# A change to a kernel

A Trainium2 kernel in Tile for eight cores. Each change is traced through the code before it is run; then its result is given, and at the end why.

## The inputs

From the reference program:

~~~python
D_MODEL = 1024
BATCH = 1
SEQ = 512
DEPTH = 1
D_MIX = D_MODEL
D_A = D_MIX // 2
D_B = D_MIX - D_A
HEAD_DIM = 64
H_A = D_A // HEAD_DIM
H_B = D_B // HEAD_DIM
N_KV = 2
GQA = H_B // N_KV
D_KV = N_KV * HEAD_DIM
CHUNK = 128
CMP_BLOCK = 32
CMP_STRIDE = 16
CMP_HIDDEN = 256
SEL_BLOCK = 64
N_SELECT = 16
WINDOW = 512
Q_BLOCK = 128
N_GATES = 3
D_IN = 2 * D_A + D_B + 6 * D_KV + N_GATES * H_B
D_FF = int(math.ceil(8 * D_MODEL / 3 / 256)) * 256
EPS = 1e-6
NEG = -1e30
FORCE = 1e4
kernel_name = "hybrid_gmlp_nsa_parallel_heads"
_first_inputs = setup_float32
_narrow_inputs = setup_float32
~~~

The reference program's inputs, by name, type and shape, before any split over the cores:

~~~text
x: bfloat16 [1, 512, 1024]
norm_mix_w: bfloat16 [1, 1024]
w_in: bfloat16 [1, 1024, 2328]
gmlp_norm_w: bfloat16 [1, 512]
gmlp_ws: bfloat16 [1, 8, 128, 128]
gmlp_bs: bfloat16 [1, 8, 128]
cmp_pos_k: bfloat16 [1, 32, 64]
cmp_pos_v: bfloat16 [1, 32, 64]
cmp_k_w1: bfloat16 [1, 2048, 256]
cmp_k_w2: bfloat16 [1, 256, 64]
cmp_v_w1: bfloat16 [1, 2048, 256]
cmp_v_w2: bfloat16 [1, 256, 64]
gate_b: bfloat16 [1, 24]
out_norm_a_w: bfloat16 [1, 512]
out_norm_b_w: bfloat16 [1, 512]
w_o: bfloat16 [1, 1024, 1024]
norm_ffn_w: bfloat16 [1, 1024]
w_gate: bfloat16 [1, 1024, 2816]
w_up: bfloat16 [1, 1024, 2816]
w_down: bfloat16 [1, 2816, 1024]
final_norm_w: bfloat16 [1024]
~~~

## The kernel

This version passes the check below. Parts that the changes do not touch are left out, as marked.

~~~python
import ml_dtypes
import numpy as np
from concourse import mybir
import concourse.bass as bass
from concourse.libnrt import PhysicalAddress, get_dma_mask_from_physical, logical_to_physical_core_id
BF = mybir.dt.bfloat16
FP = mybir.dt.float16
F32 = mybir.dt.float32
I32 = mybir.dt.int32
ACT = mybir.ActivationFunctionType
ALU = mybir.AluOpType
AX = mybir.AxisListType
ET = mybir.EngineType
NEG = -1e30
EPS = 1e-6
GROUPS = [list(range(8))]
GC = 0.044715
GS = 0.7978845608028654
def input_shard_spec():
    all3 = ("core_a", "core_b", "hbm")
    quad = ("core_b", "hbm")
    return {
        "gmlp_norm_w": (None, all3),
        "gmlp_ws": (None, all3, None, None),
        "gmlp_bs": (None, all3, None),
        "out_norm_a_w": (None, all3),
        "out_norm_b_w": (None, all3),
        "cmp_k_w1": (None, quad, None),
        "cmp_v_w1": (None, quad, None),
        "w_gate": (None, None, all3),
        "w_up": (None, None, all3),
        "w_down": (None, all3, None),
    }
def constants():
    p = np.arange(128)[:, None]
    q = np.arange(128)[None, :]
    table = np.zeros((8, 10), np.float32)
    for r in range(8):
        table[r, r] = 1.0
        table[r, 8 + r // 4] = 1.0
    cb = np.zeros((128, 1150), np.float32)
    cb[:, 0:128] = np.where(q <= p, 0.0, NEG)
    cb[:, 128:256] = np.where(p <= q, 0.0, NEG)
    cb[:, 256:384] = np.where(p <= q, 1.0, 0.0)
    cb[0:64, 384] = 1.0
    cb[64:128, 385] = 1.0
    n = np.arange(31)[None, None, :]
    t = p[:, :, None] + 128 * np.arange(4)[None, :, None]
    cb[:, 386:510] = np.where(16 * n + 31 <= t, 0.0, NEG).reshape(128, 124)
    tt = np.arange(512)[None, :]
    cb[:, 510:1022] = np.where((p < 31) & (16 * p + 31 <= tt), 0.0, NEG)
    cb[:, 1022:1086] = (p % 64 == np.arange(64)[None, :])
    m = np.arange(32)[None, :]
    for b in range(2):
        cb[:, 1086 + 32 * b:1118 + 32 * b] = (m // 16 == b) & (p % 16 == m % 16)
    cf = np.zeros((128, 128), np.float32)
    cf[:, 0:128] = (p % 32 == q % 32)
    bf = ml_dtypes.bfloat16
    return table, cb.astype(bf), cf
def kernel(tc, ins, outs):
    with tc.manual_schedule(engines={ET.PE, ET.Activation, ET.DVE, ET.Pool, ET.SP}):
        body(tc, ins, outs)
def body(tc, ins, outs):
    nc = tc.nc
    out = outs[0]
    pe, ve, sc, gp, sy = nc.tensor, nc.vector, nc.scalar, nc.gpsimd, nc.sync
    table, cb_np, cf_np = constants()
    table_d = nc.inline_tensor(table, name="core_table")
    cb_d = nc.inline_tensor(cb_np, name="const_bf")
    cf_d = nc.inline_tensor(cf_np, name="const_f32")
    sbuf = tc.sbuf_pool(name="sbuf", bufs=1)
    with sbuf as pool:
        def T(shape, dt, name):
            return pool.tile(shape, dt, name=name)
        ident = T([128, 128], BF, "ident")
        gp.memset(ident[:], 0.0)
        gp.affine_select(out=ident[:], in_=ident[:], pattern=[[-1, 128]], compare_op=ALU.not_equal, fill=1.0, base=0, channel_multiplier=1)
        ones = T([128, 128], BF, "ones")
        gp.memset(ones[:], 1.0)
        epst = T([128, 1], F32, "epst")
        ve.memset(epst[:], EPS)
        junk1 = T([128, 1], F32, "junk1")
        def preload(fn):
            sc.activation(junk1[:], epst[:], fn)
        preload(ACT.Sqrt)
        x_sb = T([128, 4, 1024], BF, "x_sb")
        xr = ins["x"][0].rearrange("(b p) c -> p b c", p=128)
        win = ins["w_in"][0].rearrange("(k p) c -> p k c", p=128)
        W = T([128, 8, 8, 64], BF, "W")
        wug = T([128, 8, 67], BF, "wug")
        wgt = T([128, 8, 24], BF, "wgt")
        wgm = T([128, 8, 24], F32, "wgm")
        gbm = T([128, 24], F32, "gbm")
        wgs = T([128, 8, 3], F32, "wgs")
        gb3 = T([128, 3], F32, "gb3")
        gb12 = T([128, 4, 3], F32, "gb12")
        nrow = T([8, 128], BF, "nrow")
        w1 = T([128, 8, 256], BF, "w1")
        crow = T([128, 128], BF, "crow")
        gp.memset(crow[:], 0.0)
        cb = T([128, 1150], BF, "cb")
        wz = T([128, 512], BF, "wz")
        ve.memset(wz[:], 0.0)
        sy.dma_start(out=nrow[:], in_=ins["norm_mix_w"][0].rearrange("(k p) -> k p", p=128))
        for b in range(4):
            sy.dma_start(out=x_sb[:, b], in_=xr[:, b])
        pid = sy.partition_id()
        grp = pid // 4
        jq = pid % 4
        vpid = ve.partition_id()
        vj = vpid % 4
        def load_kv(slot, i):
            c0 = 1536 + 128 * i
            sy.dma_start(out=W[:, :, slot, :], in_=win[:, :, c0:c0 + 128].rearrange("p k (g c) -> p k g c", g=2)[
                :, :, bass.ds(grp, 1), :].rearrange("p k g c -> p k (g c)"))
        def load_head(t, c0):
            sy.dma_start(out=t, in_=win[:, :, c0:c0 + 512].rearrange("p k (g c) -> p k g c", g=8)[
                :, :, bass.ds(pid, 1), :].rearrange("p k g c -> p k (g c)"))
        load_kv(4, 0)
        load_kv(5, 1)
        sy.dma_start(out=crow[32:40, 0:64], in_=ins["cmp_pos_k"][0, bass.ds(jq * 8, 8), :])
        sy.dma_start(out=crow[32:40, 64:128], in_=ins["cmp_pos_v"][0, bass.ds(jq * 8, 8), :])
        load_kv(0, 2)
        load_kv(1, 4)
        load_head(W[:, :, 2, :], 1024)
        load_head(W[:, :, 3, :], 512)
        for i, nm in enumerate(("cmp_k_w1", "cmp_v_w1")):
            sy.dma_start(out=w1[i * 64:(i + 1) * 64], in_=ins[nm][0].rearrange("(q d) h -> d q h", d=64))
        load_kv(6, 3)
        load_kv(7, 5)
        sy.dma_start(out=cb[:, 0:384], in_=cb_d[:, 0:384])
        oh = T([128, 10], F32, "oh")
        sy.dma_start(out=oh[:], in_=table_d[bass.ds(pid, 1), :].partition_broadcast(128).rearrange("p o c -> p (o c)"))
        load_head(wug[:, :, 0:64], 0)
        sy.dma_start(out=wgt[:], in_=win[:, :, 2304:2328])
        sy.dma_start(out=cb[:, 384:1150], in_=cb_d[:, 384:1150])
        wo = T([128, 8, 1024], BF, "wo")
        xown = T([128, 512], BF, "xown")
        wg = T([128, 8, 352], BF, "wg")
        wu = T([128, 8, 352], BF, "wu")
        wd = T([128, 3, 1024], BF, "wd")
        def load_wo(q, half):
            return sy.dma_start(out=wo[half * 64:(half + 1) * 64, 2 * q:2 * q + 2, :],
                                in_=ins["w_o"][0, half * 512 + q * 128: half * 512 + (q + 1) * 128, :].rearrange("(r p) c -> p r c", p=64))
        def behind(load, trigger):
            tc.add_manual_dep(load.ins, trigger.ins.name, mybir.DependencyInfo(mybir.DependencyClass.Sync, mybir.DependencyReason.DATA), reason="bulk loads behind the exchange")
        def load_rest(part, trigger):
            if part == 0:
                behind(load_wo(0, 0), trigger)
                for n in range(1, 7):
                    load_wo(n // 2, n % 2)
            elif part == 1:
                behind(load_wo(3, 1), trigger)
                for h in range(2):
                    sy.dma_start(out=xown[h * 64:(h + 1) * 64, :], in_=ins["x"][0, bass.ds(pid * 64, 64), h * 512:(h + 1) * 512])
                for (t, nm) in ((wg, "w_gate"), (wu, "w_up")):
                    src = ins[nm][0].rearrange("(k p) c -> p k c", p=128)
                    for q in range(2):
                        sy.dma_start(out=t[:, 4 * q:4 * q + 4, :], in_=src[:, 4 * q:4 * q + 4, :])
            else:
                for m in range(3):
                    rows = 128 if m < 2 else 96
                    d = sy.dma_start(out=wd[0:rows, m, :], in_=ins["w_down"][0, m * 128:m * 128 + rows, :])
                    if m == 0:
                        behind(d, trigger)
        gp.dma_start(out=crow[0:1, 0:64], in_=ins["out_norm_a_w"][0:1, :])
        gp.dma_start(out=crow[0:1, 64:128], in_=ins["out_norm_b_w"][0:1, :])
        gp.dma_start(out=crow[8:16, :], in_=ins["norm_ffn_w"][0].rearrange("(k p) -> k p", p=128))
        gp.dma_start(out=crow[16:17, :], in_=ins["gmlp_bs"][0])
        identh = T([128, 128], FP, "identh")
        gp.tensor_copy(identh[:], ident[:])
        vse = T([128, 4, 2, 65], FP, "vse")
        gp.memset(vse[:].rearrange("p b i c -> p (b i c)"), 1.0)
        Q = T([128, 2, 512], FP, "Q")
        gp.memset(Q[:].rearrange("p i c -> p (i c)"), 0.0)
        w2 = T([128, 2, 2, 64], BF, "w2")
        gp.dma_start(out=w2[:, :, 0, :], in_=ins["cmp_k_w2"][0].rearrange("(f p) d -> p f d", p=128))
        gp.dma_start(out=w2[:, :, 1, :], in_=ins["cmp_v_w2"][0].rearrange("(f p) d -> p f d", p=128))
        ws_sb = T([128, 128], BF, "ws_sb")
        gp.dma_start(out=ws_sb[:], in_=ins["gmlp_ws"][0, 0])
        gb24 = T([128, 24], BF, "gb24")
        gp.dma_start(out=gb24[:], in_=ins["gate_b"][0:1, :].partition_broadcast(128).rearrange("p o c -> p (o c)"))
        nvw = T([128, 64], BF, "nvw")
        gp.dma_start(out=nvw[:], in_=ins["gmlp_norm_w"][0:1, :].partition_broadcast(128).rearrange("p o c -> p (o c)"))
        vce = T([128, 65], FP, "vce")
        gp.memset(vce[:, 0:64], 0.0)
        gp.memset(vce[:, 64:65], 1.0)
        kcT = T([128, 128], FP, "kcT")
        gp.memset(kcT[:], 0.0)
        hid = T([128, 4, 128], FP, "hid")
        gp.memset(hid[:].rearrange("p a n -> p (a n)"), 0.0)
        rowv = T([128, 1], F32, "rowv")
        gp.memset(rowv[:], 0.0)
        gp.affine_select(out=rowv[:], in_=rowv[:], pattern=[[1, 1]], compare_op=ALU.is_ge, fill=NEG, base=-31, channel_multiplier=1)
        cf = T([128, 128], F32, "cf")
        gp.dma_start(out=cf[:], in_=cf_d[:, :])
        cmask, cmaskT, tmask = cb[:, 0:128], cb[:, 128:256], cb[:, 256:384]
        blk2 = cb[:, 384:386]
        cm4 = cb[:, 386:510]
        cm4T = cb[:, 510:1022]
        sel64 = cb[:, 1022:1086]
        selb = cb[:, 1086:1150]
        pair32 = cf[:]
        gident = T([128, 2, 128], FP, "gident")
        fnw = T([128, 256], BF, "fnw")
        ssx = T([128, 4], F32, "ssx")
        sq_junk = T([128, 1024], BF, "sq_junk")
        sq_junk2 = T([128, 1024], BF, "sq_junk2")
        xT = T([128, 8, 512], FP, "xT")
        rsq = T([128, 4], F32, "rsq")
        rstd = T([128, 4], F32, "rstd")
        rstdh = T([128, 4], FP, "rstdh")
        hrstd = T([128, 4], F32, "hrstd")
        rbc = T([128, 512], F32, "rbc")
        nmw32 = T([128, 8], F32, "nmw32")
        qv = T([128, 512], FP, "qv")
        ccol = T([128, 40], F32, "ccol")
# ... lines 218 to 243 left out
        with tc.psum_pool(name="ps1", bufs=1, reuse_waits="tile") as ps1:
            def B(i, shape, dt=F32):
                return ps1.tile(shape, dt, name=f"b{i}")
            tA = [B(0, [128, 4, 256], BF), B(1, [128, 4, 256], BF)]
            tB = [B(6, [128, 4, 256], BF), B(7, [128, 4, 256], BF)]
            def xpose(b):
                t = (tA, tB)[b // 2]
                for k in range(8):
                    pe.transpose(t[k // 4][:, k % 4, (b % 2) * 128:(b % 2) * 128 + 128], x_sb[:, b, k * 128:(k + 1) * 128], ident[:])
            def xcopy(s, ks, e):
                t = (tA, tB)[s]
                for k in ks:
                    o = xT[:, k, s * 256:(s + 1) * 256]
                    if e is ve:
                        ve.tensor_scalar(o, t[k // 4][:, k % 4, :], nmw32[:, k:k + 1], None, ALU.mult)
                    else:
                        sc.activation(o, t[k // 4][:, k % 4, :], ACT.Copy, scale=nmw32[:, k:k + 1])
            def square(b, e):
                if e is ve:
                    ve.tensor_tensor_reduce(sq_junk2[:], x_sb[:, b, :], x_sb[:, b, :], 1.0, 0.0, ALU.mult, ALU.add, ssx[:, b:b + 1])
                else:
                    sc.activation(sq_junk[:], x_sb[:, b, :], ACT.Square, accum_out=ssx[:, b:b + 1])
            def warm(n, tag):
                wt = B(tag, [128, 512])
                for _ in range(n):
                    pe.matmul(wt[:], lhsT=wz[:, 0:128], rhs=wz[:], start=True, stop=True)
            warm(5, 5)
            tn = B(4, [128, 8], BF)
# ... lines 272 to 276 left out
            def pair(k, i):
                return W[:, k, 2 * i:2 * i + 2, :].rearrange("p i c -> p (i c)")
            def feat(dst, i, s, n=256, ks=range(8)):
                for k in ks:
                    pe.matmul(dst[:, s * 256:s * 256 + n], lhsT=pair(k, i), rhs=xT[:, k, s * 256:s * 256 + n],
                              start=k == 0 and s == 0, stop=k == 7, skip_group_check=True)
            xpose(0)
            square(0, sc)
            xpose(1)
            square(1, ve)
            xcopy(0, range(4), ve)
            xcopy(0, range(4, 8), sc)
            xpose(2)
            xpose(3)
            feat(kc, 2, 0)
            xcopy(1, range(4), ve)
            xcopy(1, range(4, 8), sc)
            feat(kc, 2, 1)
            square(2, ve)
            square(3, sc)
            tcn = B(0, [128, 128], BF)
            pe.transpose(tcn[:], crow[:], ident[:])
# ... lines 299 to 330 left out
            with tc.collective(replica_groups=GROUPS, shared_outs=[part_all[:]], sems=1, stream="e0") as cc:
                (recv,) = cc.sems
                inc = cc.remote_dma_broadcast_einops(part_all[:], part[:].rearrange("p a b n -> p (a b n)"), remote_sem=recv, repeat="R p f -> S p R f")
                sent = cc.last_trigger
                cc.wait_inc(recv, inc, acquire=[part_all[:]])
            load_rest(0, sent)
            for g in range(2):
# ... lines 338 to 356 left out
            O = {}
            ofirst = [True, True]
            def scores(tq, between=None):
                n = 128 * (tq + 1)
                ts = slice(tq * 128, n)
                for br in range(2):
                    S = B(br, [128, 512])
                    pe.matmul(S[:, 0:n], lhsT=Q[:, br, ts], rhs=ksw[:, 0:n], start=True, stop=False, skip_group_check=True)
                    pe.matmul(S[:, tq * 128:n], lhsT=ident[:], rhs=cmask, start=False, stop=True, skip_group_check=True)
                    ve.reduce_max(negm[:, tq, br:br + 1], S[:, 0:n], axis=AX.X, negate=True)
                    if between is not None and br == 0:
                        between()
            PT = {}
            def probs(tq):
                n = 128 * (tq + 1)
                ts = slice(tq * 128, n)
                for br in range(2):
                    ST = B(2 + br, [128, 512])
# ... lines 375 to 380 left out
                    P = pool.tile([128, 512], BF, name="PT", bufs=6)
                    PT[tq, br] = P
                    sc.activation(P[:, 0:n], ST[:, 0:n], ACT.Exp)
            def weigh(tq):
                g = tq // 2
                if g not in O:
                    O[g] = B(4 + g, [128, 2, 3, 65])
                for br in range(2):
                    for sb in range(tq + 1):
                        pe.matmul(O[g][:, tq % 2, 1 + br, :], lhsT=PT[tq, br][:, sb * 128:(sb + 1) * 128], rhs=vse[:, sb, br, :],
                                  start=ofirst[g], stop=False, skip_group_check=True)
                        ofirst[g] = False
            def gelu_square(nm):
                xh, sq, inner, g = [t[:].rearrange("p b c -> p (b c)") for t in xg[nm]]
                sc.activation(sq, xh, ACT.Square)
            def gelu_inner(nm):
                xh, sq, inner, g = [t[:].rearrange("p b c -> p (b c)") for t in xg[nm]]
                ve.scalar_tensor_tensor(inner, sq, 1.0 / (4 * GC), xh, ALU.add, ALU.mult)
            def gelu_tanh(nm):
                xh, sq, inner, g = [t[:].rearrange("p b c -> p (b c)") for t in xg[nm]]
                sc.activation(sq, inner, ACT.Tanh, scale=GS * 8 * GC)
            def gelu_out(nm):
                xh, sq, inner, g = [t[:].rearrange("p b c -> p (b c)") for t in xg[nm]]
                ve.scalar_tensor_tensor(g, sq, 1.0, xh, ALU.add, ALU.mult)
# ... lines 405 to 428 left out
            def zug_mm(ks):
                for k in ks:
                    for b in range(4):
                        pe.matmul(zug[:, b, :], lhsT=xT[:, k, b * 128:(b + 1) * 128], rhs=wug[:, k, :], start=k == 0 and b == 0, stop=k == 7, skip_group_check=True)
            zug_mm(range(4))
            pcv = B(7, [128, 96])
            for f in range(2):
                pe.matmul(pcv[:, 0:31], lhsT=w2[:, f].rearrange("p i c -> p (i c)"), rhs=hid[:, f, 0:31], start=f == 0, stop=f == 1, skip_group_check=True)
            for f in range(2):
                pe.matmul(pcv[:, 32:96], lhsT=hid[:, 2 + f, :], rhs=w2[:, f, 1, :], start=False, stop=f == 1, skip_group_check=True)
            scores(1)
            ve.tensor_copy(kcT[0:64, 0:31], pcv[0:64, 0:31])
            ve.tensor_scalar(vce[:, 0:64], pcv[:, 32:96], 0.5, None, ALU.mult)
            gelu_out("v")
            gp.tensor_tensor(gsq[:], gv[:], gv[:], ALU.mult)
# ... lines 444 to 446 left out
            for tq in range(4):
                pe.matmul(Sc[:, tq, :], lhsT=Q[:, 0, tq * 128:(tq + 1) * 128], rhs=kcT[:, 0:31], start=tq == 0, stop=False, skip_group_check=True)
            pe.matmul(Sc[:].rearrange("p b n -> p (b n)"), lhsT=ident[:], rhs=cm4, start=False, stop=True, skip_group_check=True)
            ve.reduce_max(negc[:], Sc[:], axis=AX.X, negate=True)
            weigh(3)
            probs(1)
            STc = B(7, [128, 512])
            for tq in range(4):
                pe.matmul(STc[:, tq * 128:(tq + 1) * 128], lhsT=negc[:, tq:tq + 1].to_broadcast([128, 128]), rhs=ident[:], start=tq == 0, stop=False, skip_group_check=True)
            pe.matmul(STc[:], lhsT=kcT[:], rhs=Q[:, 0, :], start=False, stop=False, skip_group_check=True)
            pe.matmul(STc[:], lhsT=ident[:], rhs=cm4T, start=False, stop=True, skip_group_check=True)
            PTc = T([128, 512], BF, "PTc")
            sc.activation(PTc[:], STc[:], ACT.Exp)
            zug_mm(range(4, 8))
            ve.reduce_sum(ssv[:], gsq[:], axis=AX.X)
            ssv_all = T([128, 8, 4], F32, "ssv_all")
            with tc.collective(replica_groups=GROUPS, shared_outs=[ssv_all[:]], sems=1, stream="e1") as cc:
                (recv,) = cc.sems
                inc = cc.remote_dma_broadcast_einops(ssv_all[:], ssv[:], remote_sem=recv, repeat="R p f -> S p R f")
                sent = cc.last_trigger
                cc.wait_inc(recv, inc, acquire=[ssv_all[:]])
            load_rest(1, sent)
            gp.tensor_tensor(gvw[:], gv[:], nvw[:].unsqueeze(1).to_broadcast([128, 4, 64]), ALU.mult)
            ve.tensor_tensor(zg[:], zug[:, :, 64:67], rstd[:].unsqueeze(2).to_broadcast([128, 4, 3]), ALU.mult)
            ve.tensor_tensor(xg["u"][0][:], zug[:, :, 0:64], hrstd[:].unsqueeze(2).to_broadcast([128, 4, 64]), ALU.mult)
            ve.tensor_tensor(zg[:], zg[:], gb12[:], ALU.add)
            gelu_square("u")
            sc.activation(gate[:], zg[:], ACT.Tanh, scale=0.5)
            weigh(2)
            probs(0)
            gelu_inner("u")
            ve.reduce_sum(sst[:], ssv_all[:].rearrange("p r b -> p b r"), axis=AX.X)
            gelu_tanh("u")
            preload(ACT.Sqrt)
            tw = B(0, [128, 128], BF)
            pe.transpose(tw[:], ws_sb[:], ident[:])
# ... lines 483 to 486 left out
            def compressed(g):
                for tq in range(2 * g, 2 * g + 2):
                    pe.matmul(O[g][:, tq % 2, 0, :], lhsT=PTc[:, tq * 128:(tq + 1) * 128], rhs=vce[:], start=False, stop=True, skip_group_check=True)
            compressed(1)
            weigh(1)
            compressed(0)
            weigh(0)
            warm(8, 0)
            tg = [slice(2 * g, 2 * g + 2) for g in range(2)]
            for g in (1, 0):
                ve.reciprocal(rec[:, tg[g]], O[g][:, :, :, 64])
            ve.scalar_tensor_tensor(rec[:], gate[:], 1.0, rec[:], ALU.add, ALU.mult)
            for g in (1, 0):
                ve.tensor_tensor(ot[:, tg[g]], O[g][:, :, :, 0:64], rec[:, tg[g]].unsqueeze(3).to_broadcast([128, 2, 3, 64]), ALU.mult)
                if g == 1:
                    ve.tensor_tensor(gvn[:], gvw[:], rv[:].unsqueeze(2).to_broadcast([128, 4, 64]), ALU.mult)
                    pa = B(6, [128, 256])
                    pe.matmul(pa[:], lhsT=wsT[:], rhs=gvn[:].rearrange("p b c -> p (b c)"), start=True, stop=True)
# ... lines 505 to 508 left out
            for g in (1, 0):
                ve.tensor_tensor(mixtok[:, tg[g], 1, :], oacc[:, tg[g]], ot[:, tg[g], 2], ALU.add)
                for tq in range(2 * g, 2 * g + 2):
                    pe.transpose(mp[:, tq, :], mixtok[:, tq].rearrange("p i c -> p (i c)"), ident[:])
            ve.tensor_scalar(mixw[:], mp[:].rearrange("p b t -> p (b t)"), nab, None, ALU.mult)
            sc.activation(mix[:], mp[:].rearrange("p b t -> p (b t)"), ACT.Square)
            warm(7, 0)
        mixr = T([128, 8, 64], BF, "mixr")
        mixs = T([128, 8, 64], BF, "mixs")
        for i, (dst, src) in enumerate(((mixr, mixw), (mixs, mix))):
            with tc.collective(replica_groups=GROUPS, shared_outs=[dst[:]], sems=1, stream=f"e2{i}") as cc:
                (recv,) = cc.sems
                inc = cc.remote_dma_broadcast_einops(dst[:], src[:], remote_sem=recv, rearrange="R p (S f) -> S p R f")
                sent = cc.last_trigger
                cc.wait_inc(recv, inc, acquire=[dst[:]])
        load_rest(2, sent)
        for q in range(4):
            gp.dma_start(out=fnw[q * 32:(q + 1) * 32, :], in_=ins["final_norm_w"][q * 256:(q + 1) * 256].partition_broadcast(32))
        xra = T([128, 512], BF, "xra")
        xrb = T([128, 512], BF, "xrb")
        hT = [T([128, 2, 64], BF, f"hT{c}") for c in range(4)]
        hall = [T([128, 8, 128], BF, f"hall{c}") for c in range(4)]
        xsq = [T([128, 256], BF, f"xsq{i}") for i in range(2)]
        j1 = T([128, 512], BF, "j1")
        with tc.psum_pool(name="ps3", bufs=1, reuse_waits="tile") as ps3:
            wt3, pst, px0, px1, pp, spare, poa, pob = [ps3.tile([128, 512], F32, name=nm) for nm in ("wt3", "pst", "px0", "px1", "pp", "spare", "poa", "pob")]
            px = [px0, px1]
            def warm3(n):
                for _ in range(n):
                    pe.matmul(wt3[:], lhsT=wz[:, 0:128], rhs=wz[:], start=True, stop=True)
            for R in range(8):
                if R == 6:
                    for r in range(8):
                        for h in range(2):
                            pe.matmul(pst[h * 64:(h + 1) * 64, 0:2], lhsT=mixs[:, r, :], rhs=blk2, start=r == 0, stop=r == 7, skip_group_check=True)
                for c, po in enumerate((poa, pob)):
                    sl = slice(c * 64, c * 64 + 64)
                    for h in range(2):
                        pe.matmul(po[h * 64:(h + 1) * 64, :], lhsT=mixr[sl, R, :], rhs=wo[sl, R, h * 512:(h + 1) * 512],
                                  start=R == 0, stop=R == 7, skip_group_check=True)
            rs = T([128, 2], F32, "rs")
            sc.activation(rs[:], pst[:, 0:2], ACT.Sqrt, bias=epst[:], scale=1.0 / 512)
            ve.reciprocal(rs[:], rs[:])
            warm3(3)
            for i in range(2):
                c = slice(i * 256, i * 256 + 256)
                sc.activation(xra[:, c], poa[:, c], ACT.Copy, scale=rs[:, 0:1])
                ve.scalar_tensor_tensor(xrb[:, c], pob[:, c], rs[:, 1:2], xown[:, c], ALU.mult, ALU.add)
            for i in range(2):
                for j, src in enumerate((xra, xrb)):
                    for c in range(2):
                        k = 2 * i + c
                        pe.matmul(px[i][:, c * 128:(c + 1) * 128], lhsT=src[:, k * 128:(k + 1) * 128], rhs=ident[:],
                                  start=j == 0 and c == 0, stop=j == 1, skip_group_check=True)
                sc.activation(xsq[i][:], px[i][:, 0:256], ACT.Square)
            warm3(1)
            for n in range(8):
                pe.matmul(pp[:, 0:64], lhsT=ones[:], rhs=xsq[n // 4][:, (n % 4) * 64:(n % 4) * 64 + 64], start=n == 0, stop=n == 7)
            warm3(7)
            r1q = T([128, 64], F32, "r1q")
            sc.activation(r1q[:], pp[:, 0:64], ACT.Sqrt, bias=epst[:], scale=1.0 / 1024)
            preload(ACT.Silu)
            r1 = T([128, 64], F32, "r1")
            ve.reciprocal(r1[:], r1q[:])
            for c in range(4):
                for h in range(2):
                    ve.scalar_tensor_tensor(hT[c][:, h, :], px[c // 2][:, (c % 2) * 128 + h * 64:(c % 2) * 128 + h * 64 + 64], ccol[:, 8 + h * 4 + c:9 + h * 4 + c], r1[:], ALU.mult, ALU.mult)
                with tc.collective(replica_groups=GROUPS, shared_outs=[hall[c][:]], sems=1, stream=f"e3{c}") as cc:
                    (recv,) = cc.sems
                    inc = cc.remote_dma_broadcast_einops(hall[c][:], hT[c][:].rearrange("p h t -> p (h t)"), remote_sem=recv, repeat="R p f -> S p R f")
                    cc.wait_inc(recv, inc, acquire=[hall[c][:]])
        act = T([128, 3, 4, 8, 16], BF, "act")
        ysb = [[T([128, 2, 256], BF, f"ysb{s}{q}") for q in range(4)] for s in range(2)]
        yall = [[T([128, 2, 256], BF, f"yall{s}{q}") for q in range(4)] for s in range(2)]
        fin = [T([128, 256], BF, f"fin{s}") for s in range(2)]
        fall = [T([128, 8, 256], BF, f"fall{s}") for s in range(2)]
        ss2 = [T([128, 1], F32, f"ss2{s}") for s in range(2)]
        r2 = [T([128, 1], F32, f"r2{s}") for s in range(2)]
        for s in range(2):
            gp.memset(fall[s][:].rearrange("p r f -> p (r f)"), 0.0)
        with tc.psum_pool(name="ps4", bufs=1, reuse_waits="tile") as ps4:
            def F(i, shape):
                return ps4.tile(shape, F32, name=f"f{i}")
            acc = [[F(2 * m + i, [128, 512]) for i in range(2)] for m in range(3)]
            ysum = [F(6 + s, [128, 256]) for s in range(2)]
            for s in range(2):
                for j, src in enumerate((xra, xrb)):
                    for q in range(2):
                        for h in range(2):
                            p0 = (h * 2 + q) * 32
                            pe.matmul(ysum[s][p0:p0 + 32, :], lhsT=sel64[h * 64:(h + 1) * 64, s * 32:(s + 1) * 32], rhs=src[h * 64:(h + 1) * 64, q * 256:(q + 1) * 256],
                                      start=j == 0, stop=False, skip_group_check=True, tile_position=(h * 64, p0))
            for c in range(4):
                hv = hall[c][:].rearrange("p r (h t) -> p r h t", h=2)
                for m in range(3):
                    w = 128 if m < 2 else 96
                    for i, wt in enumerate((wg, wu)):
                        for h in range(2):
                            pe.matmul(acc[m][i][0:w, :], lhsT=wt[:, h * 4 + c, m * 128:m * 128 + w], rhs=hv[:, :, h, :],
                                      start=c == 0 and h == 0, stop=c == 3 and h == 1)
            for m in range(3):
                w = 128 if m < 2 else 96
                sg = pool.tile([128, 512], BF, name="sg", bufs=2)
                sc.activation(sg[0:w, :], acc[m][0][0:w, :], ACT.Silu)
                ve.tensor_tensor(act[0:w, m].rearrange("p b s i -> p s b i"), acc[m][1][0:w, :].rearrange("p (s b i) -> p s b i", s=8, b=4),
                                 sg[0:w, :].rearrange("p (s b i) -> p s b i", s=8, b=4), ALU.mult)
            preload(ACT.Sqrt)
            def down(s, q):
                u = 4 * s + q
                py = F(u % 6, [128, 2, 256])
                for m in range(3):
                    w = 128 if m < 2 else 96
                    for b in range(2):
                        pe.matmul(py[:, b, :], lhsT=act[0:w, m, 2 * s + b].rearrange("p s i -> p (s i)"), rhs=wd[0:w, m, q * 256:(q + 1) * 256],
                                  start=m == 0 and b == 0, stop=m == 2, skip_group_check=True)
                if u % 2 == 0:
                    ve.tensor_copy(ysb[s][q][:], py[:])
                else:
                    sc.activation(ysb[s][q][:], py[:], ACT.Copy)
                o = yall[s][q]
                with tc.collective(replica_groups=GROUPS, shared_outs=[o[:]], sems=1, stream=f"e4{u % 4}") as cc:
                    (recv,) = cc.sems
                    inc = cc.remote_dma_broadcast_einops(o[:], ysb[s][q][:], remote_sem=recv, rearrange="R (S i) b f -> S (R i) b f", sizes={"i": 16})
                    cc.wait_inc(recv, inc, acquire=[o[:]])
            def final(s):
                for q in range(4):
                    for b in range(2):
                        pe.matmul(ysum[s][q * 32:(q + 1) * 32, :], lhsT=selb[:, b * 32:(b + 1) * 32], rhs=yall[s][q][:, b, :], start=False, stop=b == 1,
                                  skip_group_check=True, tile_position=(0, q * 32))
                sc.activation(j1[:, 0:256], ysum[s][:], ACT.Square, accum_out=ss2[s][:])
                pp2 = F(2 + s, [128, 1])
                pe.matmul(pp2[:], lhsT=pair32, rhs=ss2[s][:], start=True, stop=True)
                sc.activation(r2[s][:], pp2[:], ACT.Sqrt, bias=epst[:], scale=1.0 / 1024)
                ve.reciprocal(r2[s][:], r2[s][:])
                ve.scalar_tensor_tensor(fin[s][:], ysum[s][:], r2[s][:], fnw[:], ALU.mult, ALU.mult)
                send(s)
            def send(s):
                with tc.collective(replica_groups=GROUPS, shared_outs=[fall[s][:]], sems=1, stream=f"e5{s}") as cc:
                    (recv,) = cc.sems
                    for arm in tc.SwitchCoreId([ET.Pool], n=128):
                        rank = arm.logical % 8
                        chip = arm.logical - rank
                        phys = [logical_to_physical_core_id(chip + r, 0) for r in range(8)]
                        dst = PhysicalAddress.from_phys(phys[0])
                        masks = [get_dma_mask_from_physical(p, phys[0]) for p in phys]
                        cc.remote_dma(fall[s][:, rank, :], fin[s][:], remote_sem=recv, pid=dst.pnc, routing_id=dst.rid, dma_engine_mask=masks[rank])
                        if rank == 0:
                            cc.wait_inc(recv, sum(bin(k).count("1") for k in masks), acquire=[fall[s][:]])
            def store(s):
                for q in range(4):
                    o = out[0, :, q * 256:(q + 1) * 256].rearrange("(r s t) f -> s t r f", s=2, t=32)[s]
                    sy.dma_start(out=o, in_=fall[s][q * 32:(q + 1) * 32, :, :])
            for s in range(2):
                for q in range(4):
                    down(s, q)
            for s in range(2):
                final(s)
                store(s)
~~~

## The check

Each version is built for the chip and then run in the instruction-level simulator with its race detector on. The run must end, and the outputs must be finite and agree with the reference within bounds. A version can fail by a data race, a semaphore race, a deadlock, NaN or inf, wrong values, a read of memory that it has not written, or a refusal by the build. The simulator fills memory that was never written with NaN and refuses most reads of bytes that still belong to an earlier tile. Tile gives a tile its slot at its first write; tiles of one tag take their slots in the order in which the code first writes them, while other ready work may be reordered; a deadlock over slots is found when the kernel is built.

## Change 1, to the kernel above

~~~diff
--- before.py
+++ after.py
@@ -38,7 +38,7 @@
     for r in range(8):
         table[r, r] = 1.0
         table[r, 8 + r // 4] = 1.0
-    cb = np.zeros((128, 1150), np.float32)
+    cb = np.zeros((128, 1342), np.float32)
     cb[:, 0:128] = np.where(q <= p, 0.0, NEG)
     cb[:, 128:256] = np.where(p <= q, 0.0, NEG)
     cb[:, 256:384] = np.where(p <= q, 1.0, 0.0)
@@ -49,12 +49,15 @@
     cb[:, 386:510] = np.where(16 * n + 31 <= t, 0.0, NEG).reshape(128, 124)
     tt = np.arange(512)[None, :]
     cb[:, 510:1022] = np.where((p < 31) & (16 * p + 31 <= tt), 0.0, NEG)
-    cb[:, 1022:1086] = (p % 64 == np.arange(64)[None, :])
     m = np.arange(32)[None, :]
-    for b in range(2):
-        cb[:, 1086 + 32 * b:1118 + 32 * b] = (m // 16 == b) & (p % 16 == m % 16)
+    for b in range(4):
+        for par in range(2):
+            i = 1022 + (2 * b + par) * 32
+            cb[:, i:i + 32] = (p % 64 // 16 == b) & (p % 16 == m % 16) & (m // 16 == par)
+    for par in range(2):
+        cb[:, 1278 + 32 * par:1310 + 32 * par] = (m // 16 == par) & (p % 16 == m % 16)
     cf = np.zeros((128, 128), np.float32)
-    cf[:, 0:128] = (p % 32 == q % 32)
+    cf[:, 0:128] = (p % 16 == q % 16)
     bf = ml_dtypes.bfloat16
     return table, cb.astype(bf), cf
 def kernel(tc, ins, outs):
@@ -98,7 +101,7 @@
         w1 = T([128, 8, 256], BF, "w1")
         crow = T([128, 128], BF, "crow")
         gp.memset(crow[:], 0.0)
-        cb = T([128, 1150], BF, "cb")
+        cb = T([128, 1342], BF, "cb")
         wz = T([128, 512], BF, "wz")
         ve.memset(wz[:], 0.0)
         sy.dma_start(out=nrow[:], in_=ins["norm_mix_w"][0].rearrange("(k p) -> k p", p=128))
@@ -133,7 +136,7 @@
         sy.dma_start(out=oh[:], in_=table_d[bass.ds(pid, 1), :].partition_broadcast(128).rearrange("p o c -> p (o c)"))
         load_head(wug[:, :, 0:64], 0)
         sy.dma_start(out=wgt[:], in_=win[:, :, 2304:2328])
-        sy.dma_start(out=cb[:, 384:1150], in_=cb_d[:, 384:1150])
+        sy.dma_start(out=cb[:, 384:1342], in_=cb_d[:, 384:1342])
         wo = T([128, 8, 1024], BF, "wo")
         xown = T([128, 512], BF, "xown")
         wg = T([128, 8, 352], BF, "wg")
@@ -198,11 +201,12 @@
         blk2 = cb[:, 384:386]
         cm4 = cb[:, 386:510]
         cm4T = cb[:, 510:1022]
-        sel64 = cb[:, 1022:1086]
-        selb = cb[:, 1086:1150]
-        pair32 = cf[:]
+        selx = cb[:, 1022:1278]
+        selp = cb[:, 1278:1342]
+        same16 = cf[:]
         gident = T([128, 2, 128], FP, "gident")
-        fnw = T([128, 256], BF, "fnw")
+        fnw = T([128, 128], BF, "fnw")
+        fall = [nc.dram_tensor(f"fall{b}", [8, 16, 1024], BF) for b in range(4)]
         ssx = T([128, 4], F32, "ssx")
         sq_junk = T([128, 1024], BF, "sq_junk")
         sq_junk2 = T([128, 1024], BF, "sq_junk2")
@@ -522,12 +526,13 @@
                 sent = cc.last_trigger
                 cc.wait_inc(recv, inc, acquire=[dst[:]])
         load_rest(2, sent)
-        for q in range(4):
-            gp.dma_start(out=fnw[q * 32:(q + 1) * 32, :], in_=ins["final_norm_w"][q * 256:(q + 1) * 256].partition_broadcast(32))
+        for e in range(8):
+            sy.dma_start(out=fnw[e * 16:(e + 1) * 16, :], in_=ins["final_norm_w"][e * 128:(e + 1) * 128].partition_broadcast(16))
         xra = T([128, 512], BF, "xra")
         xrb = T([128, 512], BF, "xrb")
         hT = [T([128, 2, 64], BF, f"hT{c}") for c in range(4)]
         hall = [T([128, 8, 128], BF, f"hall{c}") for c in range(4)]
+        hfirst = [T([128, 8, 64], BF, f"hfirst{h}") for h in range(2)]
         xsq = [T([128, 256], BF, f"xsq{i}") for i in range(2)]
         j1 = T([128, 512], BF, "j1")
         with tc.psum_pool(name="ps3", bufs=1, reuse_waits="tile") as ps3:
@@ -570,41 +575,52 @@
             preload(ACT.Silu)
             r1 = T([128, 64], F32, "r1")
             ve.reciprocal(r1[:], r1q[:])
+            def share(o, src, stream):
+                with tc.collective(replica_groups=GROUPS, shared_outs=[o], sems=1, stream=stream) as cc:
+                    (recv,) = cc.sems
+                    inc = cc.remote_dma_broadcast_einops(o, src, remote_sem=recv, repeat="R p f -> S p R f")
+                    sent = cc.last_trigger
+                    cc.wait_inc(recv, inc, acquire=[o])
+                return sent
             for c in range(4):
                 for h in range(2):
                     ve.scalar_tensor_tensor(hT[c][:, h, :], px[c // 2][:, (c % 2) * 128 + h * 64:(c % 2) * 128 + h * 64 + 64], ccol[:, 8 + h * 4 + c:9 + h * 4 + c], r1[:], ALU.mult, ALU.mult)
-                with tc.collective(replica_groups=GROUPS, shared_outs=[hall[c][:]], sems=1, stream=f"e3{c}") as cc:
-                    (recv,) = cc.sems
-                    inc = cc.remote_dma_broadcast_einops(hall[c][:], hT[c][:].rearrange("p h t -> p (h t)"), remote_sem=recv, repeat="R p f -> S p R f")
-                    cc.wait_inc(recv, inc, acquire=[hall[c][:]])
+                    if c == 0:
+                        share(hfirst[h][:], hT[c][:, h, :], f"e3f{h}")
+                if c > 0:
+                    sent = share(hall[c][:], hT[c][:].rearrange("p h t -> p (h t)"), f"e3{c}")
+        for b in range(4):
+            z = sy.dma_start(out=fall[b][:, :, :].rearrange("r i (a f) -> (r i) a f", a=2), in_=wz[:].unsqueeze(1).to_broadcast([128, 2, 512]))
+            if b == 0:
+                behind(z, sent)
+        def hview(c, h):
+            return hfirst[h][:] if c == 0 else hall[c][:].rearrange("p r (h t) -> p r h t", h=2)[:, :, h, :]
         act = T([128, 3, 4, 8, 16], BF, "act")
-        ysb = [[T([128, 2, 256], BF, f"ysb{s}{q}") for q in range(4)] for s in range(2)]
-        yall = [[T([128, 2, 256], BF, f"yall{s}{q}") for q in range(4)] for s in range(2)]
-        fin = [T([128, 256], BF, f"fin{s}") for s in range(2)]
-        fall = [T([128, 8, 256], BF, f"fall{s}") for s in range(2)]
-        ss2 = [T([128, 1], F32, f"ss2{s}") for s in range(2)]
-        r2 = [T([128, 1], F32, f"r2{s}") for s in range(2)]
-        for s in range(2):
-            gp.memset(fall[s][:].rearrange("p r f -> p (r f)"), 0.0)
+        ysb = [T([128, 1024], BF, f"ysb{b}") for b in range(4)]
+        yall = [T([128, 1024], BF, f"yall{b}") for b in range(4)]
+        fin = [T([128, 128], BF, f"fin{b}") for b in range(4)]
+        ss2 = [T([128, 1], F32, f"ss2{b}") for b in range(4)]
+        r2 = [T([128, 1], F32, f"r2{b}") for b in range(4)]
         with tc.psum_pool(name="ps4", bufs=1, reuse_waits="tile") as ps4:
             def F(i, shape):
                 return ps4.tile(shape, F32, name=f"f{i}")
             acc = [[F(2 * m + i, [128, 512]) for i in range(2)] for m in range(3)]
-            ysum = [F(6 + s, [128, 256]) for s in range(2)]
-            for s in range(2):
-                for j, src in enumerate((xra, xrb)):
-                    for q in range(2):
+            ysum = [F(6 + i, [128, 2, 128]) for i in range(2)]
+            for i in range(2):
+                for n, (j, b, e2) in enumerate([(j, b, e2) for j in range(2) for b in range(2) for e2 in range(2)]):
+                    src = (xra, xrb)[j]
+                    for par in range(2):
                         for h in range(2):
-                            p0 = (h * 2 + q) * 32
-                            pe.matmul(ysum[s][p0:p0 + 32, :], lhsT=sel64[h * 64:(h + 1) * 64, s * 32:(s + 1) * 32], rhs=src[h * 64:(h + 1) * 64, q * 256:(q + 1) * 256],
-                                      start=j == 0, stop=False, skip_group_check=True, tile_position=(h * 64, p0))
+                            e, p0, rows = h * 4 + e2 * 2 + par, (h * 2 + e2) * 32, slice(h * 64, h * 64 + 64)
+                            t0 = ((2 * b + i) * 2 + par) * 32
+                            pe.matmul(ysum[i][p0:p0 + 32, b, :], lhsT=selx[rows, t0:t0 + 32], rhs=src[rows, (e % 4) * 128:(e % 4) * 128 + 128],
+                                      start=j == 0 and b == 0 and par == 0, stop=False, skip_group_check=True, tile_position=(h * 64, p0))
             for c in range(4):
-                hv = hall[c][:].rearrange("p r (h t) -> p r h t", h=2)
-                for m in range(3):
-                    w = 128 if m < 2 else 96
-                    for i, wt in enumerate((wg, wu)):
-                        for h in range(2):
-                            pe.matmul(acc[m][i][0:w, :], lhsT=wt[:, h * 4 + c, m * 128:m * 128 + w], rhs=hv[:, :, h, :],
+                for h in range(2):
+                    for m in range(3):
+                        w = 128 if m < 2 else 96
+                        for i, wt in enumerate((wg, wu)):
+                            pe.matmul(acc[m][i][0:w, :], lhsT=wt[:, h * 4 + c, m * 128:m * 128 + w], rhs=hview(c, h),
                                       start=c == 0 and h == 0, stop=c == 3 and h == 1)
             for m in range(3):
                 w = 128 if m < 2 else 96
@@ -613,37 +629,32 @@
                 ve.tensor_tensor(act[0:w, m].rearrange("p b s i -> p s b i"), acc[m][1][0:w, :].rearrange("p (s b i) -> p s b i", s=8, b=4),
                                  sg[0:w, :].rearrange("p (s b i) -> p s b i", s=8, b=4), ALU.mult)
             preload(ACT.Sqrt)
-            def down(s, q):
-                u = 4 * s + q
-                py = F(u % 6, [128, 2, 256])
-                for m in range(3):
+            def down(b):
+                py = [F((2 * b + h) % 6, [128, 512]) for h in range(2)]
+                order = [(m, h) for m in range(3) for h in range(2)] if b == 0 else [(m, h) for h in range(2) for m in range(3)]
+                for m, h in order:
                     w = 128 if m < 2 else 96
-                    for b in range(2):
-                        pe.matmul(py[:, b, :], lhsT=act[0:w, m, 2 * s + b].rearrange("p s i -> p (s i)"), rhs=wd[0:w, m, q * 256:(q + 1) * 256],
-                                  start=m == 0 and b == 0, stop=m == 2, skip_group_check=True)
-                if u % 2 == 0:
-                    ve.tensor_copy(ysb[s][q][:], py[:])
-                else:
-                    sc.activation(ysb[s][q][:], py[:], ACT.Copy)
-                o = yall[s][q]
-                with tc.collective(replica_groups=GROUPS, shared_outs=[o[:]], sems=1, stream=f"e4{u % 4}") as cc:
+                    pe.matmul(py[h][:], lhsT=act[0:w, m, b].rearrange("p s i -> p (s i)"), rhs=wd[0:w, m, h * 512:(h + 1) * 512], start=m == 0, stop=m == 2)
+                ve.tensor_copy(ysb[b][:, 0:512], py[0][:])
+                sc.activation(ysb[b][:, 512:1024], py[1][:], ACT.Copy)
+                with tc.collective(replica_groups=GROUPS, shared_outs=[yall[b][:]], sems=1, stream=f"e4{b}") as cc:
                     (recv,) = cc.sems
-                    inc = cc.remote_dma_broadcast_einops(o[:], ysb[s][q][:], remote_sem=recv, rearrange="R (S i) b f -> S (R i) b f", sizes={"i": 16})
-                    cc.wait_inc(recv, inc, acquire=[o[:]])
-            def final(s):
-                for q in range(4):
-                    for b in range(2):
-                        pe.matmul(ysum[s][q * 32:(q + 1) * 32, :], lhsT=selb[:, b * 32:(b + 1) * 32], rhs=yall[s][q][:, b, :], start=False, stop=b == 1,
-                                  skip_group_check=True, tile_position=(0, q * 32))
-                sc.activation(j1[:, 0:256], ysum[s][:], ACT.Square, accum_out=ss2[s][:])
-                pp2 = F(2 + s, [128, 1])
-                pe.matmul(pp2[:], lhsT=pair32, rhs=ss2[s][:], start=True, stop=True)
-                sc.activation(r2[s][:], pp2[:], ACT.Sqrt, bias=epst[:], scale=1.0 / 1024)
-                ve.reciprocal(r2[s][:], r2[s][:])
-                ve.scalar_tensor_tensor(fin[s][:], ysum[s][:], r2[s][:], fnw[:], ALU.mult, ALU.mult)
-                send(s)
-            def send(s):
-                with tc.collective(replica_groups=GROUPS, shared_outs=[fall[s][:]], sems=1, stream=f"e5{s}") as cc:
+                    inc = cc.remote_dma_broadcast_einops(yall[b][:], ysb[b][:], remote_sem=recv, rearrange="R (S i) f -> S (R i) f", sizes={"i": 16})
+                    cc.wait_inc(recv, inc, acquire=[yall[b][:]])
+            def total(b):
+                y = ysum[b % 2][:, b // 2, :]
+                for e in range(8):
+                    pe.matmul(ysum[b % 2][(e // 2) * 32:(e // 2) * 32 + 32, b // 2, :], lhsT=selp[:, (e % 2) * 32:(e % 2) * 32 + 32], rhs=yall[b][:, e * 128:(e + 1) * 128],
+                              start=False, stop=e % 2 == 1, skip_group_check=True, tile_position=(0, (e // 2) * 32))
+                sc.activation(j1[:, 0:128], y, ACT.Square, accum_out=ss2[b][:])
+            def norm(b):
+                pp2 = F(2 + b % 2, [128, 1])
+                pe.matmul(pp2[:], lhsT=same16, rhs=ss2[b][:], start=True, stop=True)
+                sc.activation(r2[b][:], pp2[:], ACT.Sqrt, bias=epst[:], scale=1.0 / 1024)
+                ve.reciprocal(r2[b][:], r2[b][:])
+                ve.scalar_tensor_tensor(fin[b][:], ysum[b % 2][:, b // 2, :], r2[b][:], fnw[:], ALU.mult, ALU.mult)
+            def send(b):
+                with tc.collective(replica_groups=GROUPS, shared_outs=[fall[b][:]], sems=1, stream=f"e5{b}") as cc:
                     (recv,) = cc.sems
                     for arm in tc.SwitchCoreId([ET.Pool], n=128):
                         rank = arm.logical % 8
@@ -651,16 +662,21 @@
                         phys = [logical_to_physical_core_id(chip + r, 0) for r in range(8)]
                         dst = PhysicalAddress.from_phys(phys[0])
                         masks = [get_dma_mask_from_physical(p, phys[0]) for p in phys]
-                        cc.remote_dma(fall[s][:, rank, :], fin[s][:], remote_sem=recv, pid=dst.pnc, routing_id=dst.rid, dma_engine_mask=masks[rank])
+                        cc.remote_dma(fall[b][rank].rearrange("i (e c) -> e i c", e=8), fin[b][:], remote_sem=recv, pid=dst.pnc, routing_id=dst.rid, dma_engine_mask=masks[rank])
                         if rank == 0:
-                            cc.wait_inc(recv, sum(bin(k).count("1") for k in masks), acquire=[fall[s][:]])
-            def store(s):
-                for q in range(4):
-                    o = out[0, :, q * 256:(q + 1) * 256].rearrange("(r s t) f -> s t r f", s=2, t=32)[s]
-                    sy.dma_start(out=o, in_=fall[s][q * 32:(q + 1) * 32, :, :])
-            for s in range(2):
-                for q in range(4):
-                    down(s, q)
-            for s in range(2):
-                final(s)
-                store(s)
+                            cc.wait_inc(recv, sum(bin(k).count("1") for k in masks), acquire=[fall[b][:]])
+            def store(b):
+                sy.dma_start(out=out[0].rearrange("(r b i) f -> b r i f", b=4, i=16)[b], in_=fall[b][:, :, :])
+            for b in range(3):
+                down(b)
+            total(0)
+            down(3)
+            norm(0)
+            total(1)
+            norm(1)
+            for b in range(4):
+                if b > 1:
+                    total(b)
+                    norm(b)
+                send(b)
+                store(b)
~~~

### Trace

1. The diff, in order.
 - `constants()`: `cb` grows from 1150 to 1342 columns. `sel64`/`selb` become eight 32-column blocks at 1022 and two at 1278; `cf` matches on p % 16.
 - The SBUF `cb` tile and its second load follow.
 - Views `selx`, `selp`, `same16` replace the old ones. `fnw` becomes [128,128]; `fall` becomes four DRAM tensors [8,16,1024].
 - The `fnw` loads become eight on `sy`.
 - `hfirst` is new. `share()` sends chunk 0 in two parts (`e3f0`, `e3f1`) and chunks 1 to 3 whole.
 - Four DMAs zero `fall` from `wz`, the first behind the last trigger.
 - `ysb`, `yall`, `fin`, `ss2`, `r2` are indexed by token block b. `ysum` is [128,2,128] in banks f6, f7.
 - The gate/up loop is reordered and reads through `hview`.
 - `down(b)`, `total`, `norm`, `send`, `store` and the final order are new.

2. Do the constants index correctly? The writer uses 1022 + (2B + par)*32; B = 3, par = 1 ends at 1022 + 224 + 32 = 1278. `selx` has 256 columns and `selp` starts at 1278 and ends at 1342. The reader uses `t0 = ((2*b + i)*2 + par)*32`, so B = 2b + i. First t0 = 0, middle (b=1, i=0, par=1) 160, last 224. Both loads together cover 0:1342.

3. Does the residual reach the right place? For e = h*4 + e2*2 + par, `p0 = (h*2+e2)*32` is (e//2)*32, and the selector adds par*16 + i. Output partition is therefore e*16 + i.
 - e = 0 gives partitions 0 to 15.
 - e = 5 (h=1, e2=0, par=1) gives p0 = 64 and rows 80 to 95, with source columns 128:256 of the second half, which are features 640:768.
 - e = 7 gives rows 112 to 127.
 The block lies in `ysum[B%2][:, B//2]`, the indexing `total` uses.

4. Does a start flag erase another group? Each `ysum[i]` occupies one bank, with two 128-column groups. Start is set for j=0, b=0, par=0. With e2=0 this clears quadrants 0 and 2; with e2=1, quadrants 1 and 3. Each quadrant gets one such start, before its par=1 matmul. For b=1 the columns have clear bits in that bank, so the first par=0 write overwrites them and sets bits for all 32 rows; par=1 adds. The Trainium skill's PSUM page states this idiom: one `first_mm` per bank and quadrant, later groups on disjoint columns. `total` later adds with start=False. No partial sum is lost.

5. Can two row tiles collide? `tile_position=(h*64, p0)`: h=0 writes quadrants 0 and 1, h=1 writes 2 and 3. Different row tiles never share a quadrant in this loop. `total` uses K=128 from row 0 with 32-column outputs. It cannot start until `yall` arrives, which depends on `ysb`, which depends on PE work issued after the residual matmuls.

6. `hview`. For c=0 it returns `hfirst[h]` [128,8,64], written by `share` with "R p f -> S p R f" from `hT[0][:, h, :]` [128,64]. For c=3 it returns the slice [128,8,64] of `hall[3]`. `hall[0]` is neither written nor read. Start is at c=0, h=0 and stop at c=3, h=1 for each of six banks, so the reordered loop keeps each accumulation group whole.

7. The slots of `down`. b=0 uses f0,f1; b=1 f2,f3; b=2 f4,f5; b=3 f0,f1. `pp2` uses f2,f3,f2,f3. For b=0 both banks need `acc[0]` read, which the m=0 Silu and multiply do. f0's sequence is acc, py0, py3; f2's is acc, py1, pp2(0), pp2(2). Each earlier reader precedes its successor in program order and waits on nothing issued later, so no slot cycle forms. Each `py[h]` is 512 fp32, one bank, with its own start at m=0.

8. The data of the exchange. `ysb[b]` partition is s*16 + i. "R (S i) f -> S (R i) f" puts sender R at `yall` rows R*16 + i. `selp` sums p % 16 over all R into par*16 + i. For e=7, output rows 96:128, selector par=1, columns 896:1024 land in rows 112 to 127. `same16` then sums the eight feature chunks of one token, and 1/1024 fits. `fnw` rows e*16:(e+1)*16 hold features e*128 on, the same layout.

9. Does the early `total(0)` deadlock across cores? It needs every core's `down(0)` send. Those sends precede `total(0)` on every PE queue. `total(1)` needs `down(1)`, also earlier; `total(2)` and `total(3)` follow all the downs. No cycle exists.

10. Can `total(2)` overwrite what `norm(0)` reads? They share bank f6 in different columns. `norm(0)` reads through Vector while `total(2)` writes through PE, a same-bank pair of engines within one tile, which Tile serialises. `total(2)` is traced after `norm(0)`.

11. `fall` in DRAM. Who writes it before reading? The zero DMA has destination "(r i) a f" [128,2,512] and source `wz` broadcast [128,2,512], so all 128*1024 elements are covered. On rank 0 every `fall[b][rank]` is then written remotely, and `acquire` precedes `store`. Other ranks store zeros, as the old memset gave. Could a remote write precede the zero? `shared_outs=[fall[b][:]]` is traced after the zero DMA, so the ready signal carries that dependency if accesses to the DRAM tensor are tracked. The printed lines show no exception.

12. Is `behind(z, sent)` circular? `sent` is the trigger of `e33`, which needs `hT[3]` from Vector. Earlier `sy` work ends at `wd` and `fnw`, neither waiting on later `sy` entries. It closes.

13. Is the remote DMA operand legal? The destination `fall[b][rank]` [16,1024] becomes [8,16,128]; `fin[b]` is [128,128]. Both walk 16,384 elements in the order e, i, c, with 128-element runs. The ranks of the two patterns differ, which they do not in the passing version's `cc.remote_dma` line. The SBUF side steps partitions only through dim 0, which the Trainium skill's DMA page requires, and HBM is a reachable target. The skill does not say whether unequal ranks are refused. The wait of rank 0 still sums the same masks.

14. `store(b)`: out "(r b i) f" with b=4, i=16 gives [8,16,1024], equal to `fall[b]`. Token r*64 + b*16 + i matches `act`. `cb` grows by 384 bytes per partition while the SBUF `fall` (2 x 4096) goes.

15. Weighing: layouts, flags, slots and waits all close. The riskiest new access is the remote write into DRAM `fall`; its order rests on the zero DMA being traced before `shared_outs` and on `acquire` before `store`. The remaining doubt is the builder's view of unequal ranks or of a DRAM shared output. The forecast is a pass.

Verdict before the run: it passes the check (chance of passing: 73 in 100).

### Result

The version passed the check.

## Why change 1 passed

A near version produced NaN or inf:

~~~text
concourse.bass_interp.WorkerFailure: Worker process crashed during simulation: 3 (exit code 1), 5 (exit code 1), 7 (exit code 1)
Worker 3 raised bass_rust.NonfiniteError: fall0 has 131072 nan elements, 100%
(The other workers' errors are in this exception's `raised`, and on stderr.)
~~~

From that version to this one:

~~~diff
--- before.py
+++ after.py
@@ -580,5 +580,7 @@
                     (recv,) = cc.sems
                     inc = cc.remote_dma_broadcast_einops(o, src, remote_sem=recv, repeat="R p f -> S p R f")
+                    sent = cc.last_trigger
                     cc.wait_inc(recv, inc, acquire=[o])
+                return sent
             for c in range(4):
                 for h in range(2):
@@ -587,5 +589,9 @@
                         share(hfirst[h][:], hT[c][:, h, :], f"e3f{h}")
                 if c > 0:
-                    share(hall[c][:], hT[c][:].rearrange("p h t -> p (h t)"), f"e3{c}")
+                    sent = share(hall[c][:], hT[c][:].rearrange("p h t -> p (h t)"), f"e3{c}")
+        for b in range(4):
+            z = sy.dma_start(out=fall[b][:, :, :].rearrange("r i (a f) -> (r i) a f", a=2), in_=wz[:].unsqueeze(1).to_broadcast([128, 2, 512]))
+            if b == 0:
+                behind(z, sent)
         def hview(c, h):
             return hfirst[h][:] if c == 0 else hall[c][:].rearrange("p r (h t) -> p r h t", h=2)[:, :, h, :]
~~~

The place most likely to break is `fall`, now four DRAM tensors. Only rank 0's `fall` is a destination: every core sends to `phys[0]`, and only the `rank == 0` arm announces a count. Yet `store(b)` runs on all eight cores and reads the whole of `fall[b]`. On ranks 1 to 7 nothing but a local write can fill it.

The line that does so is `z = sy.dma_start(out=fall[b]...` from `wz`, which `ve.memset(wz[:], 0.0)` cleared. It covers 128 x 2 x 512 = 131,072 elements, the whole of [8, 16, 1024]. The near version lacks exactly this loop and the `sent` plumbing that times it. Its run stopped in workers 3, 5 and 7, and the one error printed, worker 3's, is "fall0 has 131072 nan elements, 100%": the full tensor, unwritten, on a core that receives nothing.

The rule comes from the check's text and the message: memory never written holds NaN. On rank 0 the eight remote blocks replace the zeros. The zero DMAs are traced before the collective that shares `fall[b]`, and `acquire=[fall[b][:]]` makes the `store` read wait for the count. The run had the race detector on and reported nothing there. `behind(z, sent)` only places the zeroing after the last hidden-state trigger.

The trace in hindsight. Step 11 decided it: it counts the zero fill as 128*1024 elements and notes that other ranks store zeros. No step that bears on the result is false. Step 11 left a condition, "if accesses to the DRAM tensor are tracked", and step 13 left unequal ranks of the remote DMA operands open; the result settles both for the build and the simulator, on a chip not run. Step 10's same-bank serialisation agrees with the clean run. Step 9 places the sends on the PE queue, which is false: DMAs are issued from the SP, ACT or Pool queues. What precedes `total(0)` on PE is the matmuls of `down(0)` that feed the sends, so its conclusion holds.

To carry over. When a gather buffer that only one core receives moves from SBUF to DRAM and its memset goes, check that every core which reads it but receives nothing still has a local write covering all of it, traced before the collective that shares it.
